# A change to a kernel

A Trainium2 kernel in raw Bass. Each change is traced through the code before it is run; then its result is given, and at the end why.

## The inputs

From the reference program:

~~~python
D_MODEL = 2048
BATCH = 1
SEQ = 256
DEPTH = 1
MIX_WIDTH = D_MODEL
FOURIER_WIDTH = MIX_WIDTH // 2
N_FOURIER_GROUPS = 4
FOURIER_GROUP_DIM = FOURIER_WIDTH // N_FOURIER_GROUPS
ATTN_WIDTH = MIX_WIDTH - FOURIER_WIDTH
HEAD_DIM = 128
N_HEADS = ATTN_WIDTH // HEAD_DIM
WINDOW_DILATIONS = ((128, 1), (512, 4), (2048, 16))
D_FF = 4 * D_MODEL
IN_WIDTH = FOURIER_WIDTH + 3 * ATTN_WIDTH
RMS_EPS = 1e-6
CTX_LEN = 256
GRID_W = 64
N_DIR = 2
MIX_WIDTH_2 = D_MODEL
GLA_HEADS = 4
GLA_WIDTH = MIX_WIDTH_2 // 2
GLA_DV = GLA_WIDTH // GLA_HEADS
GLA_DK = GLA_DV // 2
GLA_LR = 16
GLA_NORMALIZER = 16.0
MLSTM_HEADS = 4
MLSTM_WIDTH = MIX_WIDTH_2 - GLA_WIDTH
MLSTM_DV = MLSTM_WIDTH // MLSTM_HEADS
MLSTM_DK = MLSTM_DV // 2
CHUNK = 64
D_FF_2 = 128 * ((8 * D_MODEL // 3 + 127) // 128)
CONV_K = 3
EPS = 1e-6
PROJ_WIDTH = sum(PROJ_SIZES)
PROJ_SPLITS = tuple(int(s) for s in np.cumsum(PROJ_SIZES)[:-1])
_drawn_inputs = setup_inputs
def setup_inputs(seed=0):
    out = dict(first_inputs(seed))
    for name, value in second_inputs(seed + 1).items():
        if name != "x":
            out[name + "_2"] = value
    return out
def setup_inputs(seed=0):
    import zlib
    import numpy as np
    out = dict(_drawn_inputs(seed))
    spreads = {}
    factors = {'norm_mix_g': 3.703,
     'b_mod_2': 2.698,
     'gla_g_norm_2': 3.257,
     'mlstm_g_norm_2': 4.619,
     'conv_b_2': 23.508,
     'norm_mlp_g': 3.173,
     'g_norm2_2': 3.252}
    for name, (base, spread) in spreads.items():
        noise = np.random.default_rng([zlib.crc32(name.encode()), seed]).standard_normal(out[name].shape)
        drawn = base * np.exp(spread * noise) if base else spread * noise
        out[name] = __import__('jax').numpy.asarray(drawn.astype(out[name].dtype))
    for name, factor in factors.items():
        out[name] = (out[name] * factor).astype(out[name].dtype)
    return out
~~~

## The kernel

This version passes the check below. Parts that the changes do not touch are left out, as marked.

~~~python
import numpy as np
import concourse.bass as bass
from concourse import mybir
from contextlib import ExitStack
F32 = mybir.dt.float32
F32R = mybir.dt.float32r
U8 = mybir.dt.uint8
ALU = mybir.AluOpType
ACT = mybir.ActivationFunctionType
AX = mybir.AxisListType
P = 128
TOK = 256
TC = TOK // P
D = 2048
KD = D // P
# ... lines 16 to 23 left out
DV = 256
# ... lines 25 to 34 left out
NBLK = 512
# ... lines 36 to 62 left out
class Phase:
# ... lines 64 to 89 left out
    def plus_tiles(self, n, i, times=1):
        return n + i * (times * self.per_iter)
    def main_at(self, b, t):
        return self.seq0 + b * self.per_block + t
# ... lines 94 to 128 left out
        p.main0, p.blk0 = mains, blk
# ... lines 130 to 160 left out
def program(nc, t_in, gates_out, out):
    PH = plan()
    BY = {p.name: p for p in PH}
    ctx = ExitStack()
    with ctx:
# ... lines 166 to 180 left out
        uhi, ulo = u2[:, :, 0, :], u2[:, :, 1, :]
# ... lines 182 to 197 left out
        colA = at("colA", [P, 6, KD], F32, 229344 - 640)
# ... lines 199 to 215 left out
        bias = z_at("bias", [P, 512], F32, 74 * K)
# ... lines 217 to 219 left out
        tpv = z_at("tpv", [P, 2, 512], F32, 24 * K)
# ... lines 221 to 273 left out
        QZ = z_at("QZ", [P, 2, H, TOK], F32, 8 * K, True)
        KZ = z_at("KZ", [P, 2, H, TOK], F32, 16 * K, True)
        ST = z_at("ST", [P, H, TC, P], F32, 24 * K, True)
# ... lines 277 to 303 left out
        PSA = ctx.enter_context(nc.psum_tensor("PSA", [P, 8, 512], F32))
# ... lines 305 to 309 left out
        hi_done, lo_done, tile_used = sem("hi_done"), sem("lo_done"), sem("tile_used")
        acc_free = sem("acc_free")
# ... lines 312 to 320 left out
        sumsq, varr, stdd, diag_done, tp_ready, tp_val, tp_hi = (sem(n) for n in (
            "sumsq", "varr", "stdd", "diag_done", "tp_ready", "tp_val", "tp_hi"))
# ... lines 323 to 330 left out
        blk2 = {n: sem(n) for n in (
            "ws_split", "nar_ready", "nar_done", "glr_ready", "glr_done", "dec_ready", "dec_done",
            "abs_done", "row_taken", "gate_done", "gm_done", "row_ready", "suf_ready", "suf_exp", "ke_done", "st_ready",
# ... lines 334 to 340 stand in the diff
        ident = ca[:, OFF_A["ident"][0]:OFF_A["ident"][0] + P]
        def cA(name):
            a, n = OFF_A[name]
# ... lines 344 to 353 left out
        SUMMED = {"out1": 1, "dn1_3": 3, "lat": 4, "out2": 5, "dn2_2": 6}
        PARTED = ["out1", "dn1_3", "out2", "dn2_2"]
        WITH_SHIFT = [2, 3, 5]
        NARROW = {"inC": 0, "inL": 1}
        GROUPS_OF_NORMS = (slice(4, 6), slice(0, 4), slice(6, 8))
# ... lines 359 to 361 left out
        X_PIECES = (slice(0, 512), slice(512, 1024), slice(1024, D))
# ... lines 363 to 372 left out
            at_ += steps(p) * p.iters * p.blocks + (p.name == "out2")
# ... lines 374 to 399 left out
        def tp_banks(j):
            if j == 4:
                return (4, 5, 4, 5, 6, 7, 4, 5)
            if j == 1:
                return (4, 5, 6, 7, 0, 1, 2, 3)
            if j == 0:
                return (2, 3, 4, 5, 6, 7, 2, 3)
            return ((4, 5, 6, 7) if j == 2 else (0, 1, 6, 7) if j == 5 else (2, 3, 5, 7)) * 2
        block = ctx.enter_context(nc.Block())
        @block.sync
        def _(sp):
            def load(dst, src, name):
                sp.dma_start(dst, src).then_inc(ld[name], 16)
            def tile(src, p, i, q):
# ... lines 414 to 416 left out
                else:
                    sp.wait_ge(tile_used, p.plus_tiles(q + 1 - SLOTS, i))
# ... lines 419 to 475 left out
            def x_piece(n):
                cols = X_PIECES[n]
# ... lines 478 to 484 left out
            def extra(p):
# ... lines 486 to 497 left out
                if p.name == "dn1_3":
                    sp.wait_ge(mod_used, BY["inC"].mod0)
# ... lines 500 to 515 left out
                if p.name == "dn2_0":
                    sp.wait_ge(acc_free, BY["up2_0"].blk0)
# ... lines 518 to 522 left out
            for t, pieces, on_act in ((0, LAST_0, LAST_0_ACT), (1, LAST_1, LAST_1_ACT)):
                for n, (c0, c1) in enumerate(pieces):
# ... lines 525 to 528 left out
                    sp.dma_start(out[t * P:(t + 1) * P, c0:c1], h[:, t, c0:c1]).then_inc(ld["out"], 16)
            sp.wait_ge(ld["out"], 16 * (len(LAST_0) + len(LAST_1)))
        @block.tensor
        def _(pe):
# ... lines 533 to 564 left out
            def by_halves(p, i, b, nblk, inside={}):
                xh, xl = (ahi, alo) if p.name.startswith("dn") else (uhi, ulo)
                pe.wait_ge(acc_free, nblk - 1)
                for tt in range(TC):
                    s_ = slice(tt * P, (tt + 1) * P)
                    for t in range(p.per_block):
# ... lines 571 to 577 left out
                        if tt:
                            mm.then_inc(tile_used, 1)
                            if t in inside:
                                inside[t]()
                    if not tt:
                        mm.then_inc(B["last_half"], 1)
            def token_tile(p, i, b, t):
                wh, wl = weights(p, i, b, t)
                xh, xl = (ahi, alo) if p.name.startswith("dn") else (uhi, ulo)
                for kk in range(2):
                    k = 2 * t + kk
                    if k >= p.k:
                        continue
                    for tt in range(TC):
                        c = slice(kk * 512, kk * 512 + 512)
                        s_ = slice(tt * P, (tt + 1) * P)
                        mm = product(PSA[:, p.bank(b) + tt, :], xh[:, k, s_], xl[:, k, s_], wh[:, c], wl[:, c], k == 0, k == p.k - 1)
                return mm
            def fourier_tile(t):
# ... lines 597 to 599 left out
                token_tile(BY["out1"], 0, 0, t).then_inc(tile_used, 1)
            def half_transposed(ns, t):
                banks = tp_banks(5)
                pe.wait_ge(diag_done, 7 + t)
                for n in ns:
                    for kk in range(2):
                        mm = pe.matmul(PSA[:, banks[n], kk * TOK + t * P:kk * TOK + (t + 1) * P], h[:, t, (2 * n + kk) * P:(2 * n + kk + 1) * P], diag0[:, t, :],
# ... lines 607 to 612 stand in the diff
                for n in range(8):
                    pe.wait_ge(u_ready, 40 + n + 1)
                    for f in range(2):
                        wh, wl = w[2 * f + n // 4]
                        bank = p.bank(0) + f
                        ks = [(k, slice((k % 8) * P, (k % 8 + 1) * P)) for k in (2 * n, 2 * n + 1)]
                        if n == 7:
                            for k, c in ks:
                                pe.matmul(PSA[:, bank, 0:TOK], wl[:, c], uhi[:, k, :], start=False, stop=False)
                        for k, c in ks:
                            mm = pe.matmul(PSA[:, bank, :], wh[:, c], u_pair[:, k, :], start=k == 0, stop=k == KD - 1)
                            if n == 7:
                                mm.then_inc(tile_used, 1)
                        if n < 7:
                            for k, c in ks:
                                pe.matmul(PSA[:, bank, 0:TOK], wl[:, c], uhi[:, k, :], start=False, stop=False)
                    if n < 4:
                        transposes(5, (n + 4,))
            def stream(p, u0=None, a0=None, between={}, at_cut=None):
                def body(i, part):
                    first = isinstance(i, int) and i == 0
                    for b in range(p.blocks):
                        nblk = p.blk0 + b + i * p.blocks
# ... lines 636 to 645 left out
                        for t in range(NG if p.name == "out1" and new else 4 if p.name == "up2_0" and new else 0, p.per_block):
                            if t == 0 and not (isinstance(nblk, int) and nblk < 2):
                                pe.wait_ge(acc_free, nblk - 1)
# ... lines 649 to 675 left out
                            mm.then_inc(tile_used, 1)
# ... lines 677 to 679 left out
            def transposes(j, ns):
                banks = tp_banks(j)
                for n in ns:
                    if n == 0 and j not in (0, 1, 4):
                        pe.wait_ge(diag_done, 2 * [0, None, 1, 2, None, 3][j] + 2)
                    if j == 1 and n in (0, 6):
                        pe.wait_ge(acc_free, BY["up1_0"].blk0 - (n == 0))
                    elif j == 4 and n % 2 == 0:
                        pe.wait_ge(B["y_done"], n // 2 + 1)
                    if j == 4 and n in (2, 3):
                        pe.wait_ge(u_ready, 8 * j + n - 1)
                    if n == 4 and j == 4:
                        pe.wait_ge(B["mo_add"], H)
                    if j == 0 and n >= 6:
                        pe.wait_ge(u_ready, n - 5)
                    elif n >= 4 and j > 1:
                        pe.wait_ge(u_ready, 8 * j + n - 3)
                    if j == 0 and n % 2 == 0 and n < 6:
                        pe.wait_ge(ld[f"x{n // 2}"], 16)
                    for kk in range(2):
                        for t in range(TC):
                            k = 2 * n + kk
                            if j == 4:
                                src = zl[:, t, Y_BLOCKS[k // 4], (k % 4) * P:(k % 4 + 1) * P]
                            elif j == 2:
                                src = xc[:, t, k * P:(k + 1) * P]
                            else:
                                src = h[:, t, k * P:(k + 1) * P]
                            dst = PSA[:, banks[n], kk * TOK + t * P:kk * TOK + (t + 1) * P]
                            if j in (0, 1, 4):
                                mm = pe.transpose(dst, src, ident)
                            else:
                                mm = pe.matmul(dst, src, (diag1 if j == 3 else diag0)[:, t, :], start=True, stop=True)
                    mm.then_inc(tp_ready, 1)
# ... lines 714 to 716 left out
            pe.wait_ge(ld["ident"], 16)
            keep_awake(4)
            transposes(0, (0, 1))
# ... lines 720 to 726 stand in the diff
                    if g >= 1:
                        pe.wait_ge(fa_act, g)
                        pe.wait_ge(fa_dve, g)
                    for c in range(2):
                        for t in range(TC):
# ... lines 732 to 737 stand in the diff
                    if g >= 1:
                        pe.wait_ge(fb_done, g)
                    for c2 in range(2):
                        for name, freqs in (("dft_cos", slice(0, EVEN)), ("dft_nsin", slice(EVEN, TOK))):
# ... lines 742 to 756 left out
                if s < NH:
                    if s >= 1:
                        pe.wait_ge(qk_done, s)
                    for n, c0 in enumerate((1024, 2048)):
# ... lines 761 to 806 left out
            def gate_matrix_rows(x, bank):
                pe.wait_ge(B["gm_done"], x + 1)
                for kind in range(2):
                    for t in range(TC):
                        dst = PSA[0:8, bank, kind * TOK + t * P:kind * TOK + (t + 1) * P]
# ... lines 812 to 817 left out
            pe.wait_ge(acc_free, BY["inL"].blk0)
            for z in range(2):
                for t in range(TC):
                    dst = PSA[:, 2 * z + t, :]
# ... lines 822 to 828 left out
                    else:
                        pe.matmul(dst, cA("one16"), LA4(0, 1), start=True, stop=False)
                        mm = pe.matmul(dst, cA("pre"), LA4(1, 1), start=False, stop=True)
                    mm.then_inc(B["suf_ready"], 1)
            pe.wait_ge(B["mr_rev"], 1)
# ... lines 834 to 848 left out
            for n in range(8):
                z, hd = n // 4, n % 4
                if n >= 2:
                    pe.wait_ge(B["cn_done"], n - 1)
# ... lines 853 to 861 stand in the diff
                for hd in range(H):
                    for t in range(TC):
                        mm = pe.transpose(PSA[:, b0 + hd // 2, (hd % 2) * TOK + t * P:(hd % 2) * TOK + (t + 1) * P],
# ... lines 865 to 906 left out
            def gate_columns():
                pe.wait_ge(B["dg_done"], 1)
                pe.wait_ge(B["mr_rev"], 2)
# ... lines 910 to 912 left out
                mm.then_inc(B["gc_ready"], 1)
            def weights_of_head(hd):
# ... lines 915 to 918 left out
                else:
                    pe.wait_ge(B["gc_done"], 1)
                    pe.wait_ge(B["kt_exp"], 2)
                    pe.wait_ge(B["mask_done"], 1)
                    pe.wait_ge(B["hl_lo"], 1)
                for z in range(2):
# ... lines 925 to 927 left out
                    pe.matmul(diag, identr[:, :], maskr[z][:, :].unsqueeze(1).broadcast_to([P, 2, P]), start=False, stop=True).then_inc(B["arg_ready"], 1)
# ... lines 929 to 932 left out
                mm.then_inc(B["int_ready"], 1)
# ... lines 934 to 937 left out
            def head_outputs(hd, z):
# ... lines 939 to 945 left out
                else:
                    pe.wait_ge(B["mv_ones"], 1)
                for jc in range(TC):
                    dst = PSA[:, 6 + jc, 0:DV + 2]
# ... lines 950 to 954 left out
            def gated_outputs(t):
                for h2 in range(2):
                    if t == 0:
                        pe.wait_ge(B["go_done"], h2 + 1)
                    for hh in range(2):
                        hd = 2 * h2 + hh
                        dst = PSA[:, 2 + h2, hh * DV:(hh + 1) * DV]
# ... lines 962 to 968 left out
            pe.wait_ge(acc_free, BY["out2"].blk0)
# ... lines 970 to 980 left out
            pe.wait_ge(B["mt_act"], 2)
# ... lines 982 to 1016 left out
            pe.wait_ge(acc_free, BY["up2_0"].blk0)
# ... lines 1018 to 1023 left out
        def _(act):
# ... lines 1025 to 1032 left out
            def last_deviation(t):
                act.wait_ge(varr, len(SUMMED) + 1 + t)
                AF(stat[:, 6, 2 + t:3 + t], stat[:, 6, t:t + 1], ACT.Sqrt, scale=1.0 / D, bias=cst[:, 63:64]).then_inc(stdd, 1)
            def last_scaled(t, pieces, on_act):
                act.wait_ge(B["inv_done"], TC + t + 1)
                for n in on_act:
                    c0, c1 = pieces[n]
# ... lines 1040 to 1043 left out
            def evacuate(p, i, b):
# ... lines 1045 to 1047 left out
                if p.evac in ("z1", "zc", "zl"):
                    act.wait_ge(tile_used, end)
                    z = {"z1": z1[:, :, :].rearrange("p t (n c) -> p t n c", c=512), "zc": zc, "zl": zl}[p.evac]
                    if p.evac == "z1":
# ... lines 1052 to 1055 left out
                        ins.then_inc(acc_free, 1)
                        return
                    if p.evac == "zl" and nb >= 10:
                        for t in range(TC):
                            ins = AF(mv[:, t, 2 * nb - 20:2 * nb - 18, 0:DV], PSA[:, b0 + t, :].rearrange("p (e d) -> p e d", e=2), ACT.Copy)
                        ins.then_inc(acc_free, 1)
                        return
                    if p.evac == "zc" and nb >= 4:
                        for t in range(TC):
                            ins = AF(mvc[:, t, 2 * nb - 8:2 * nb - 6, 0:DV], PSA[:, b0 + t, :].rearrange("p (e d) -> p e d", e=2), ACT.Copy)
                        ins.then_inc(acc_free, 1)
# ... lines 1067 to 1069 left out
                    AF(z[:, 1, nb, :], PSA[:, b0 + 1, :], func).then_inc(acc_free, 1)
                if p.name == "dn2_2" and nb == p.blocks - 1:
# ... lines 1072 to 1074 left out
                    last_scaled(0, LAST_0, LAST_0_ACT)
                    act.wait_ge(acc_free, p.blk0 + nb + 1)
                    part_square(p.name, nb, 1)
# ... lines 1078 to 1083 stand in the diff
                    part_square(p.name, nb, 0)
                    act.wait_ge(acc_free, p.blk0 + nb + 1)
                    part_square(p.name, nb, 1)
                if p.kind == "feat":
                    low = sq[:, :].rearrange("p (f t) -> p f t", f=4) if p.evac == "up1" else vlow[:, 0:p.main // 2, :]
                    act.wait_ge(tile_used, end)
# ... lines 1090 to 1092 left out
                    else:
                        act.wait_ge(acc_free, p.blk0 + nb)
                    AF(low, PSA[:, b0:b0 + p.main // 2, TOK:2 * TOK], ACT.Copy).then_inc(low_copied, 1)
                if p.evac == "up1":
                    ab = int(p.name[4]) * 4 + nb + 1
                    act.wait_ge(acc_free, p.blk0 + nb + 1)
# ... lines 1099 to 1108 left out
            def gated_high(p, i, b):
# ... lines 1110 to 1112 left out
                if w == 2:
                    dst = ahi[:, :, :].rearrange("p (n f) t -> p n f t", f=2)[:, nb + p.dest // 2, :, :]
                else:
                    dst = ahi[:, p.dest:p.dest + 1, :]
                AF(dst, sv[:, 0:w, :], ACT.Copy).then_inc(a_hi, 1)
# ... lines 1118 to 1122 left out
            def split(p, i, b, t):
                n = p.main_at(b, t)
                w = TW
                if p.k == 11 and t == p.per_block - 1:
                    w = NBLK
                act.wait_ge(arrived[n % SLOTS], p.plus_tiles(16 * (n // SLOTS + 1), i, 2))
                AF(whi[:, n % SLOTS, 0:w], raw[:, n % SLOTS, 0:w], ACT.Copy).then_inc(hi_done, 1)
# ... lines 1130 to 1140 left out
            def gates(x, part):
# ... lines 1142 to 1146 left out
                else:
                    AF(TM[:, :], TM[:, :], ACT.Ln, bias=1.0).then_inc(B["abs_done"], 1)
# ... lines 1149 to 1159 left out
            def mods_all_used():
                act.wait_ge(mod_used, BY["out2"].mod0)
# ... lines 1162 to 1208 left out
            def deviation(s):
# ... lines 1210 to 1213 left out
                AF(stat[:, s, 2:4], stat[:, s, 0:2], ACT.Sqrt, scale=1.0 / D, bias=cst[:, 63:64]).then_inc(stdd, 1)
# ... lines 1215 to 1223 left out
                    AF(junk[:, :] if src is xc else sqx[:, t, :], src[:, t, :], ACT.Square, accum_out=stat[:, s, t:t + 1]).then_inc(sumsq, 1)
                deviation(s)
            def transposes_hi(j, A, Bc, ns=range(8)):
# ... lines 1227 to 1238 stand in the diff
                return modT[:, n * KD:(n + 1) * KD, who]
            def start():
                act.wait_ge(c_done, 1)
                AF(stat[:, 7, 3:4], cst[:, 63:64], ACT.Identity)
                act.wait_ge(ld["vec"], 16)
            def mix1():
                for s in range(NH + 3):
                    g = s // 2
                    if s % 2 == 0 and g < NG:
                        act.wait_ge(fa_ready, 2 * g + 1)
# ... lines 1249 to 1254 stand in the diff
                            act.wait_ge(fc_ready, g)
                        halves = PSA[:, 2, :].rearrange("p (c k) -> p c k", c=2)
                        AF(nv[:, :, :], halves[:, :, EVEN:TOK], ACT.Copy)
                        AF(re[:, :, 0:EVEN:P], halves[:, :, 0:EVEN:P], ACT.Copy).then_inc(fb_act, 1)
                    g = s // 2 - 1
                    if s % 2 == 0 and 0 <= g < NG:
                        act.wait_ge(fc_ready, g + 1)
                        AF(uhi[:, 2 * g:2 * g + 2, :], PSA[:, 3, :], ACT.Copy).then_inc(fc_hi, 1)
# ... lines 1263 to 1268 left out
                    if 0 <= hd < NH:
                        act.wait_ge(neg_max, hd + 1)
                        for t in range(TC):
                            AF(lg[:, hd % 2, t, :], lg[:, hd % 2, t, :], ACT.Exp, bias=astat[:, hd, t:t + 1],
# ... lines 1273 to 1277 left out
                            act.wait_ge(o_ready, hd - 1)
                        AF(pT[:, hd % 2, :, :], PSA[:, 6, :], ACT.Copy).then_inc(pt_done, 1)
                    hd = s - 3
# ... lines 1281 to 1287 stand in the diff
            def norm_2(t):
                if t:
                    act.wait_ge(acc_free, BY["up2_0"].blk0)
                else:
                    act.wait_ge(h_part, PARTED.index("out2") * 4 + 4)
# ... lines 1293 to 1298 stand in the diff
                act.wait_ge(ld["ws"], 16)
                AF(wsh[:, :, :], wsr[:, :, :], ACT.Copy).then_inc(B["ws_split"], 1)
            def context_states():
                act.wait_ge(B["w_arg"], 1)
                AF(rows[:, 5, :], rows[:, 4, :], ACT.Exp, bias=mctx[:, 1:2]).then_inc(B["mr_exp"], 1)
# ... lines 1304 to 1306 left out
                for n in range(4):
                    act.wait_ge(B["st_ready"], n + 1)
                    AF(S0[:, n // 2, 2 * (n % 2):2 * (n % 2) + 2, :], PSA[:, n, :], ACT.Copy).then_inc(B["st_done"], 1)
# ... lines 1310 to 1312 left out
            def masks():
                AF(hl[:, :, :, :].rearrange("p z h c -> p (z h c)"), ident[0:40, 0:1].broadcast_to([40, 10 * P]), ACT.Copy, scale=0.0).then_inc(B["hl_zero"], 1)
# ... lines 1315 to 1317 left out
                for z in range(2):
                    ins = AF(maskr[z][:, :], cA("inc_b" if z else "inc_f"), ACT.Copy, scale=-16.0 * NEG, bias=NEG)
                ins.then_inc(B["mask_done"], 1)
            def row_highs():
                act.wait_ge(B["w_arg"], 2)
                AF(gate_max[:, 0, :], row_end, ACT.Exp, scale=-1.0)
                AF(gate_exp[:, :], row_max, ACT.Exp, bias=mctx[:, 0:1]).then_inc(B["mr_exp"], 1)
                act.wait_ge(B["mr_exp"], 2)
                act.wait_ge(B["hl_zero"], 1)
                AF(hl[0:8, 0, 1:3, :].rearrange("p h c -> p (h c)"), row_max, ACT.Copy)
                AF(hl[0:8, 0, 3:5, :].rearrange("p h c -> p (h c)"), gate_exp[:, :], ACT.Copy)
                AF(hl[0:8, 0, 0, :], row_max[:, P:TOK], ACT.Copy).then_inc(B["hl_hi"], 1)
                AF(hl[0:8, 1, 0:2, :].rearrange("p h c -> p (h c)"), gate_exp[:, ::-1], ACT.Copy)
                AF(hl[0:8, 1, 2:4, :].rearrange("p h c -> p (h c)"), row_max[:, ::-1], ACT.Copy)
                AF(hl[0:8, 1, 4, :], row_max[:, TOK - 1:P - 1:-1], ACT.Copy).then_inc(B["hl_hi"], 1)
            def heads2():
# ... lines 1334 to 1345 left out
                def head_weights(hd):
                    for z in range(2):
                        r = 2 * hd + z
                        act.wait_ge(B["arg_ready"], r + 1)
                        if r >= 3:
                            act.wait_ge(B["mo_ready"], r - 2)
                        for t in range(TC):
                            c = (slice(0, 2), slice(2, 3))[t] if z == 0 else (slice(0, 1), slice(1, 3))[t]
                            ins = AF(WW[:, r % 3, c, :], PSA[:, z, 0:384].rearrange("p (h c) -> p h c", h=3)[:, c, :], ACT.Exp,
                                     bias=gcol[:, 0, z, t, 4 * z + hd:4 * z + hd + 1])
# ... lines 1356 to 1373 left out
                def take_far(lev):
# ... lines 1375 to 1378 left out
                    dst = ST[:, :, :, :].rearrange("p e t j -> p (e t) j")
# ... lines 1380 to 1383 left out
                for z in range(2):
                    act.wait_ge(B["cum_ready"], z + 1)
                    AF(EA[:, z, :, :], PSA[:, 6 - 2 * z:8 - 2 * z, :], ACT.Exp, scale=1.0 / 16.0).then_inc(B["cum_done"], 1)
# ... lines 1387 to 1396 left out
                act.wait_ge(B["mt_ready"], 1)
                AF(mqT[:, :, :], PSA[:, 6:8, :], ACT.Copy).then_inc(B["mt_act"], 1)
                act.wait_ge(B["mt_ready"], 2)
                AF(mkT[:, :, :], PSA[:, 4:6, :], ACT.Copy, scale=DK ** -0.5).then_inc(B["mt_act"], 1)
# ... lines 1401 to 1405 left out
                act.wait_ge(B["gc_done"], 1)
# ... lines 1407 to 1512 left out
        def _(dve):
            ch = Chain(dve, dve_step)
            TT, TS, STT, CP = dve.tensor_tensor, dve.tensor_scalar, dve.scalar_tensor_tensor, dve.tensor_copy
            def evacuate(p, i, b):
# ... lines 1517 to 1531 left out
                if p.name == "dn2_2" and nb == p.blocks - 1:
                    cols = slice(nb * NBLK, (nb + 1) * NBLK)
# ... lines 1534 to 1550 left out
                elif p.evac == "gres":
# ... lines 1552 to 1564 left out
                    if p.name == "dn2_2":
# ... lines 1566 to 1569 left out
                        cols = slice(nb * NBLK, (nb + 1) * NBLK)
# ... lines 1571 to 1582 left out
            def last_norm(t, pieces, on_act):
# ... lines 1584 to 1588 left out
                for n, (c0, c1) in enumerate(pieces):
                    if n not in on_act:
                        TS(h[:, t, c0:c1], hg[:, t, c0:c1], stat[:, 6, 2 + t:3 + t], None, ALU.mult).then_inc(B["fin_done"], 1)
# ... lines 1592 to 1619 left out
            def gated_low(p, i, b):
# ... lines 1621 to 1629 left out
                TT(dl, sv[:, 0:w, :], dh, ALU.subtract).then_inc(a_ready, 1)
# ... lines 1631 to 1640 left out
            def evacuate_low(p, i, b):
# ... lines 1642 to 1644 left out
                TT(alo[:, :, :].rearrange(f4, f=4)[:, nb, :], sq[:, :], ahi[:, :, :].rearrange(f4, f=4)[:, nb, :],
                   ALU.subtract).then_inc(a_ready, 1)
            def split(p, i, b, t):
                n = p.main_at(b, t)
                w = TW
                if p.k == 11 and t == p.per_block - 1:
                    w = NBLK
                dve.wait_ge(hi_done, p.main0 + b * p.per_block + t + 1 + i * p.per_iter)
                TT(wlo[:, n % SLOTS, 0:w], raw[:, n % SLOTS, 0:w], whi[:, n % SLOTS, 0:w], ALU.subtract).then_inc(lo_done, 1)
            def mod_sum(p, i, b, j, who, vectors):
# ... lines 1655 to 1658 left out
                if who == 0:
                    dve.wait_ge(mod_here[m % 2], p.counted(16 * (m // 2 + 1), i, 8 * p.mods_per_iter))
                    dve.wait_ge(c_silu, {"inL": 2, "out2": 3}.get(p.name, 1))
# ... lines 1662 to 1677 left out
            def low_rank_weights():
                dve.wait_ge(B["ws_split"], 2)
                TT(wl3[64:80, :, :], wlr[64:80, :, :], wl_high[64:80, :, :], ALU.subtract).then_inc(B["ws_low"], 1)
# ... lines 1681 to 1697 left out
            def gates_end(x):
                dve.wait_ge(B["abs_done"], x + 1)
                STT(LA[:, :], LA[:, :], 0.0, TM[:, :], ALU.min, ALU.subtract).then_inc(B["gate_done"], 1)
# ... lines 1701 to 1704 left out
            def stream(p, first, between={}, early=0, rest={}):
                def body(i, part):
                    for b in range(p.blocks):
                        for t in range(p.per_block):
# ... lines 1709 to 1736 left out
                            if p.name == "out2" and (i, b, t) == (1, 1, 0):
                                add_biases(BY["up2_0"].mod0, BEFORE_OUT2, NMODCH, 1).then_inc(gate2_done, 1)
# ... lines 1739 to 1746 left out
            def summed(s):
                c = list(SUMMED.values()).index(s)
                dve.wait_ge(sq_part, 8 * (c + 1))
                dve.tensor_reduce(stat[:, s, 0:2], part[:, :, :], axis=AX.X, op=ALU.add).then_inc(varr, 1)
# ... lines 1751 to 1753 left out
            def diagonals(s, where):
                for t in range(TC):
                    TS(where[:, t, :], ident, stat[:, s, 2 + t:3 + t], None, ALU.mult).then_inc(diag_done, 1)
            def transposes_lo(j, A, Bc, ns=range(8)):
                buf = tpy if j == 2 else tpv
                banks = tp_banks(j)
# ... lines 1760 to 1769 stand in the diff
                        dve.wait_ge(u_ready, 8 * j + n - 1)
# ... lines 1771 to 1781 stand in the diff
                    ins.then_inc(tp_val, 1)
                    if j == 5:
# ... lines 1784 to 1786 left out
                if Bc is not None and j != 5:
                    shifted(ns[-1])
            def modulated(n, scale, who, g):
                m = modT[:, scale * KD:(scale + 1) * KD, who]
                ch.link(STT(colA[:, n, :], m, 1.0, v_(g), ALU.add, ALU.mult))
                return colA[:, n, :]
            def shift(n, who):
                return modT[:, n * KD:(n + 1) * KD, who]
# ... lines 1795 to 1797 left out
            def mix1():
                dve.wait_ge(ld["cb"], LOADED)
                for s in range(NH + 3):
                    if s == 0:
                        ch.link(STT(bias[:, :], cB("dist"), -(2.0 ** (-8.0 / NH)), cB("logcount"), ALU.mult, ALU.add))
                    g = s // 2
                    if s % 2 == 0 and g < NG:
                        dve.wait_ge(fa_ready, 2 * g + 2)
# ... lines 1806 to 1811 stand in the diff
                        TT(re[:, :, 1:P], inner, nv[:, :, :], ALU.add)
                        TT(re[:, :, TOK - 1:P:-1], inner, nv[:, :, :], ALU.subtract).then_inc(fb_done, 1)
                    g = s // 2 - 1
                    if s % 2 == 0 and 0 <= g < NG:
                        dve.wait_ge(fc_hi, g + 1)
                        TT(ulo[:, 2 * g:2 * g + 2, :], PSA[:, 3, :], uhi[:, 2 * g:2 * g + 2, :], ALU.subtract).then_inc(fc_lo, 1)
                    hd = s - 1
                    if 0 <= hd < NH:
# ... lines 1820 to 1823 left out
                        ch.link(STT(L, PSA[:, 5, :], DH ** -0.5, bias[:, :], ALU.mult, ALU.add))
                        dve.tensor_reduce(astat[:, hd, 0:2], L, axis=AX.X, op=ALU.max, negate=True).then_inc(neg_max, 1)
                        if hd + 1 < NH:
                            ch.link(STT(bias[:, :], cB("dist"), -(2.0 ** (-8.0 * (hd + 2) / NH)), cB("logcount"), ALU.mult, ALU.add))
                        dve.wait_ge(exp_done, 2 * hd + 2)
                        ch.link(dve.reciprocal(astat[:, hd, 4:6], astat[:, hd, 2:4]))
                        for t in range(TC):
                            ins = TS(lg[:, hd % 2, t, :], lg[:, hd % 2, t, :], astat[:, hd, 4 + t:5 + t], None, ALU.mult)
                        ins.then_inc(prob_done, 1)
                    hd = s - 3
# ... lines 1834 to 1840 stand in the diff
                for t in ts:
                    STT(h[:, t, :], h[:, t, :], stat[:, s, 2 + t:3 + t], gfin1[:, :], ALU.mult, ALU.mult).then_inc(after, 1)
            def narrow_split():
                dve.wait_ge(B["ws_split"], 1)
                TT(wsl[:, :, :], wsr[:, :, :], wsh[:, :, :], ALU.subtract).then_inc(B["ws_low"], 1)
            def norm_mlp():
                transposes_lo(1, v_("g_mlp"), None)
            def mlp_scale():
                summed(1)
                dve.wait_ge(varr, list(SUMMED.values()).index(1) + 1)
                ch.link(TS(stat[:, 1, 2:4], stat[:, 1, 0:2], 1.0 / D, eps, ALU.mult, ALU.add))
                ch.link(dve.reciprocal(stat[:, 1, 2:4], stat[:, 1, 2:4]))
            def gate_rows_sum(x, rows, bank):
# ... lines 1854 to 1856 left out
                ch.link(dve.tensor_tensor_scan(rows[:, 2, :], rows[:, 1, :], rows[:, 3, :], 0.0, ALU.add, ALU.add))
            def gate_rows(part):
                if part == 1:
# ... lines 1860 to 1867 left out
                    TT(row_end, gate_max[:, 0, :], row_end, ALU.add).then_inc(B["w_arg"], 1)
                else:
                    dve.wait_ge(B["mr_exp"], 2)
                    CP(row_end, gate_max[:, 0, ::-1]).then_inc(B["mr_rev"], 1)
                    dve.wait_ge(B["hl_hi"], 2)
# ... lines 1873 to 1877 left out
                    TT(hl[32:40, 1, 4, :], row_max[:, TOK - 1:P - 1:-1], hl[0:8, 1, 4, :], ALU.subtract).then_inc(B["hl_lo"], 1)
            def context_states():
# ... lines 1880 to 1886 left out
                TS(mctx[:, 1:2], mctx[:, 0:1], -1.0, None, ALU.mult).then_inc(B["w_arg"], 1)
                dve.wait_ge(B["mr_exp"], 1)
                CP(rows[:, 6, :], rows[:, 5, ::-1]).then_inc(B["mr_rev"], 1)
# ... lines 1890 to 1899 left out
            def heads2():
                STf = ST[:, :, :, :].rearrange("p e t j -> p (e t) j")
                def first_queries(half):
                    dst = QZ[:, :, 2 * half:2 * half + 2, :].rearrange("p y e t -> p y (e t)")
                    src = gqT[:, 2 * half:2 * half + 2, :].rearrange("p e t -> p (e t)").unsqueeze(1).broadcast_to([P, 2, ONE // 2])
                    TT(dst, src, GL[1][:, ::-1, half * (ONE // 2):(half + 1) * (ONE // 2)], ALU.mult).then_inc(B["qe_done"], 1)
# ... lines 1906 to 1943 left out
                def gate_columns():
                    dve.wait_ge(B["gc_ready"], 1)
                    CP(gcol[:, :, :, :, :], PSA[:, 0, 0:64]).then_inc(B["gc_done"], 1)
                def value_ones():
                    dve.memset(mv[:, :, :, DV:DV + 2], 1.0).then_inc(B["mv_ones"], 1)
                dve.wait_ge(B["gqt_ready"], 1)
                TS(gqT[:, :, :], PSA[:, 0:2, :], DK ** -0.5, None, ALU.mult).then_inc(B["gqt_dve"], 1)
# ... lines 1951 to 1956 left out
                STT(STf, PSA[:, 0:2, :].rearrange("p b (c j) -> p (b c) j", j=P), 2.0, diag, ALU.mult, ALU.mult).then_inc(B["dg_done"], 1)
# ... lines 1958 to 1965 left out
                def weigh_head(hd):
                    for z in range(2):
# ... lines 1968 to 1970 left out
                        dve.wait_ge(B["int_ready"], hd + 1)
# ... lines 1972 to 1982 left out
                def backward_output(hd):
                    ch.link(denominators(hd, 1))
                    dve.wait_ge(B["mo_out"], hd + 1)
                    for jc in range(TC):
                        dst = zl[:, jc, (1 if hd < 2 else 7), (hd % 2) * DV:(hd % 2 + 1) * DV]
                        ins = STT(dst, PSA[:, 6 + jc, 0:DV], hden[:, 1, jc, 1:2], dst, ALU.mult, ALU.add)
                    ins.then_inc(B["mo_add"], 1)
                def scales(x):
                    dve.wait_ge(B["ss_done"], (4, 14, 16)[x])
                    c = GROUPS_OF_NORMS[x]
                    TS(rst[:, 0, :, c], rst[:, 0, :, c], 1.0 / DV, eps, ALU.mult, ALU.add).then_inc(B["rs_var"], 1)
# ... lines 1994 to 2071 left out
            def first_split(t):
                split(BY["out2"], 0, 0, t)
            def norm_2(t):
                p = BY["out2"]
                cols = slice(3 * NBLK, 4 * NBLK)
                if t:
                    dve.wait_ge(tile_used, p.plus_tiles(p.main_at(1, p.per_block - 1) + 1, 1))
                else:
                    modulated(5, 4, 0, "g_n2")
                    dve.wait_ge(B["last_half"], 1)
                ch = Chain(dve, evac_step, E0["out2"] + 3 + t)
                ch.link(TT(gtmp[:, t, :], PSA[:, p.bank(1) + t, :], gtb[:, cols], ALU.mult))
                TT(h[:, t, cols], gtmp[:, t, :], h[:, t, cols], ALU.add).then_inc(acc_free if t else h_part, 1)
                dve.wait_ge(sq_part, 31 + t)
                dve.tensor_reduce(stat[:, 5, t:t + 1], part[:, t, :], axis=AX.X, op=ALU.add).then_inc(varr, 1)
                dve.wait_ge(stdd, 5 + t)
                dve.reciprocal(stat[:, 5, 2 + t:3 + t], stat[:, 5, 2 + t:3 + t]).then_inc(B["inv_done"], 1)
                dve.wait_ge(B["inv_done"], t + 1)
                TS(diag0[:, t, :], ident, stat[:, 5, 2 + t:3 + t], None, ALU.mult).then_inc(diag_done, 1)
            def out2():
                transposes_lo(5, colA[:, 5, :], shift(3, 0))
            interlude = {"in1": mix1, "inC": context_states, "inL": heads2, "out2": out2}
            def context_diagonals():
                add_biases(BY["inC"].mod0, 0, FOR_BOTH, 2)
                add_biases(BY["inC"].mod0, FOR_BOTH, FOR_BOTH + FOR_MLP, 1)
# ... lines 2097 to 2237 left out
~~~

## The check

Each version is built for the chip and then run in the instruction-level simulator with its race detector on. The run must end, and the outputs must be finite and agree with the reference within bounds. A version can fail by a data race, a semaphore race, a deadlock, NaN or inf, wrong values, a read of memory that it has not written, or a refusal by the build. The simulator fills memory that was never written with NaN and refuses most reads of bytes that still belong to an earlier tile.

## Change 1, to the kernel above

~~~diff
--- before.py
+++ after.py
@@ -334,7 +334,7 @@
             "st_done", "w_arg", "wc_ready", "wk_done", "mvc_ones", "cn_ready", "cn_done", "gqt_ready", "gqt_act",
             "gqt_dve", "dg_ready", "dg_done", "cum_ready", "cum_done", "k_upd", "ka_done", "qe_done", "lv_ready",
             "lv_done", "far_done", "kt_ready", "kt_exp", "kt_done", "s1_ready", "s1_done", "go_ready", "go_done",
-            "last_half", "mt_ready", "mt_act", "mr_exp", "mr_rev", "gc_ready", "gc_done", "mv_ones", "hl_zero", "hl_hi", "hl_lo", "mask_done", "arg_ready", "int_ready",
+            "last_half", "half_ready", "half_high", "half_value", "mt_ready", "mt_act", "mr_exp", "mr_rev", "gc_ready", "gc_done", "mv_ones", "hl_zero", "hl_hi", "hl_lo", "mask_done", "arg_ready", "int_ready",
             "w_act", "qi_done", "ms_ready", "sw_done", "mo_ready", "den_done", "mo_out", "mo_add", "ss_done", "rs_var", "rs_std", "ws_low",
             "y_done", "fin_done", "fin_act", "inv_done")}
         B = blk2
@@ -607,6 +607,8 @@
                                        start=True, stop=True)
                     if t == TC - 1:
                         mm.then_inc(tp_ready, 1)
+                    elif n == 0:
+                        mm.then_inc(B["half_ready"], 1)
             def between_transposes(p):
                 w = [weights(p, 0, 0, t) for t in range(4)]
                 half_transposed(range(4), 1)
@@ -720,7 +722,7 @@
             keep_awake(5)
             stream(BY["in1"], u0=0, between={(0, t): lambda t=t: transposes(0, (2 * t + 2, 2 * t + 3)) for t in range(3)})
             pe.wait_ge(ld["cb"], LOADED)
-            pe.wait_ge(acc_free, BY["out1"].blk0)
+            pe.wait_ge(acc_free, BY["out1"].blk0 - 1)
             for s in range(NH + 3):
                 g = s // 2
                 if s % 2 == 0 and g < NG:
@@ -732,6 +734,8 @@
                             mm = pe.matmul(PSA[:, c, 0:TOK], z1[:, t, g * 256 + c * P:g * 256 + (c + 1) * P],
                                            cB("dft_half")[:, t * TOK:(t + 1) * TOK], start=t == 0, stop=t == 1)
                         mm.then_inc(fa_ready, 1)
+                if s == 1:
+                    pe.wait_ge(acc_free, BY["out1"].blk0)
                 if s % 2 == 1 and g < NG:
                     pe.wait_ge(fa_act, g + 1)
                     pe.wait_ge(fa_dve, g + 1)
@@ -853,9 +857,10 @@
                 for t in range(TC):
                     mm = pe.matmul(PSA[:, 4 + n % 2, 0:DV + 2], WK[:, 2 * z + t, hd * DK:(hd + 1) * DK], mvc[:, t, hd, :], start=t == 0, stop=t == 1)
                 mm.then_inc(B["cn_ready"], 1)
+            pe.wait_ge(B["st_done"], 4)
+            transposes(3, (0, 1))
             pe.wait_ge(B["cn_done"], 8)
-            pe.wait_ge(B["st_done"], 4)
-            transposes(3, range(4))
+            transposes(3, (2, 3))
             stream(BY["inL"], u0=24, between={**rest_of_transposes(BY["inL"], 3), **narrow_parts(1)},
                    at_cut=lambda part: gate_matrix_rows(1, 6) if part == 1 else None)
             def token_decay(z, b0):
@@ -1078,6 +1083,7 @@
                     last_deviation(1)
                     last_scaled(1, LAST_1, LAST_1_ACT)
                 elif p.name == "out2" and nb == 3:
+                    first_half_high()
                     norm_2(1)
                 elif p.name in SUMMED:
                     act.wait_ge(h_part, PARTED.index(p.name) * 4 + nb + 1)
@@ -1227,12 +1233,13 @@
                 banks = tp_banks(j)
                 for n in ns:
                     act.wait_ge(tp_ready, 8 * j + n + 1)
+                    c0 = P if j == 5 and n == 0 else 0
                     if A is None:
                         ins = AF(uhi[:, 2 * n:2 * n + 2, :], PSA[:, banks[n], :], ACT.Copy)
                     else:
                         for kk in range(2):
                             k = 2 * n + kk
-                            ins = AF(uhi[:, k, :], PSA[:, banks[n], kk * TOK:(kk + 1) * TOK], ACT.Identity,
+                            ins = AF(uhi[:, k, c0:TOK], PSA[:, banks[n], kk * TOK + c0:(kk + 1) * TOK], ACT.Identity,
                                      scale=A[:, k:k + 1], bias=Bc[:, k:k + 1] if Bc is not None else 0.0)
                     ins.then_inc(tp_hi, 1)
             def shift(n, who):
@@ -1249,6 +1256,8 @@
                         if g >= 2:
                             act.wait_ge(fb_ready, g - 1)
                         AF(AB[:, g % 2, 0, :], PSA[:, 0, 0:TOK], ACT.Copy).then_inc(fa_act, 1)
+                    if s == 6:
+                        split(BY["out1"], 0, 0, 0)
                     if s % 2 == 1 and g < NG:
                         act.wait_ge(fb_ready, g + 1)
                         if g >= 1:
@@ -1281,7 +1290,7 @@
                     if 0 <= hd < NH:
                         act.wait_ge(o_ready, hd + 1)
                         AF(uhi[:, 8 + hd, :], PSA[:, 7, 0:TOK], ACT.Copy).then_inc(o_hi, 1)
-                    for t in {6: (0,), 7: (1,), 8: (2,), 9: (3, 4), 10: (5, 6)}.get(s, ()):
+                    for t in {7: (1,), 8: (2,), 9: (3, 4), 10: (5, 6)}.get(s, ()):
                         split(BY["out1"], 0, 0, t)
             def norm_mlp():
                 transposes_hi(1, v_("g_mlp"), None)
@@ -1293,6 +1302,14 @@
                 part_square("out2", 3, t)
                 act.wait_ge(varr, 4 + t)
                 AF(stat[:, 5, 2 + t:3 + t], stat[:, 5, t:t + 1], ACT.Sqrt, scale=1.0 / D, bias=cst[:, 63:64]).then_inc(stdd, 1)
+            def first_half_high():
+                p = BY["out2"]
+                act.wait_ge(tile_used, p.plus_tiles(p.main_at(1, 0) + 1, 1))
+                act.wait_ge(B["half_ready"], 1)
+                A, Bc = colA[:, 5, :], shift(3, 0)
+                for k in range(2):
+                    ins = AF(uhi[:, k, 0:P], PSA[:, tp_banks(5)[0], k * TOK:k * TOK + P], ACT.Identity, scale=A[:, k:k + 1], bias=Bc[:, k:k + 1])
+                ins.then_inc(B["half_high"], 1)
             def transposes_2():
                 transposes_hi(5, colA[:, 5, :], shift(3, 0))
             def narrow_split():
@@ -1760,10 +1777,19 @@
                 v0 = 8 * WITH_SHIFT.index(j) if Bc is not None else 0
                 def shifted(n):
                     dve.wait_ge(tp_val, v0 + n + 1)
+                    c0 = P if j == 5 and n == 0 else 0
                     for kk in range(2):
                         k = 2 * n + kk
-                        ins = TS(ulo[:, k, :], buf[:, n % 2, kk * TOK:(kk + 1) * TOK], Bc[:, k:k + 1], None, ALU.add)
+                        ins = TS(ulo[:, k, c0:TOK], buf[:, n % 2, kk * TOK + c0:(kk + 1) * TOK], Bc[:, k:k + 1], None, ALU.add)
                     ins.then_inc(u_ready, 1)
+                if j == 5:
+                    dve.wait_ge(B["half_high"], 1)
+                    for k in range(2):
+                        ins = STT(buf[:, 0, k * TOK:k * TOK + P], PSA[:, banks[0], k * TOK:k * TOK + P], A[:, k:k + 1], uhi[:, k, 0:P], ALU.mult, ALU.subtract)
+                    ins.then_inc(B["half_value"], 1)
+                    dve.wait_ge(B["half_value"], 1)
+                    for k in range(2):
+                        TS(ulo[:, k, 0:P], buf[:, 0, k * TOK:k * TOK + P], Bc[:, k:k + 1], None, ALU.add)
                 for n in ns:
                     dve.wait_ge(tp_hi, 8 * j + n + 1)
                     if Bc is not None and n >= 2:
@@ -1771,11 +1797,12 @@
                     if A is None:
                         TT(ulo[:, 2 * n:2 * n + 2, :], PSA[:, banks[n], :], uhi[:, 2 * n:2 * n + 2, :], ALU.subtract).then_inc(u_ready, 1)
                         continue
+                    c0 = P if j == 5 and n == 0 else 0
                     for kk in range(2):
                         k = 2 * n + kk
-                        cols = slice(kk * TOK, (kk + 1) * TOK)
+                        cols = slice(kk * TOK + c0, (kk + 1) * TOK)
                         dst = ulo[:, k, :] if Bc is None else buf[:, n % 2, cols]
-                        ins = STT(dst, PSA[:, banks[n], cols], A[:, k:k + 1], uhi[:, k, :], ALU.mult, ALU.subtract)
+                        ins = STT(dst, PSA[:, banks[n], cols], A[:, k:k + 1], uhi[:, k, c0:TOK], ALU.mult, ALU.subtract)
                     if Bc is None:
                         ins.then_inc(u_ready, 1)
                         continue
@@ -1806,6 +1833,8 @@
                         if g >= 2:
                             dve.wait_ge(fb_ready, g - 1)
                         CP(AB[:, g % 2, 1, :], PSA[:, 1, 0:TOK]).then_inc(fa_dve, 1)
+                    if s == 6:
+                        split(BY["out1"], 0, 0, 0)
                     if s % 2 == 1 and g < NG:
                         dve.wait_ge(fb_act, g + 1)
                         inner = PSA[:, 2, :].rearrange("p (c k) -> p c k", c=2)[:, :, 1:P]
@@ -1834,7 +1863,7 @@
                     if 0 <= hd < NH:
                         dve.wait_ge(o_hi, hd + 1)
                         TT(ulo[:, 8 + hd, :], PSA[:, 7, 0:TOK], uhi[:, 8 + hd, :], ALU.subtract).then_inc(o_lo, 1)
-                    for t in {6: (0,), 7: (1,), 8: (2,), 9: (3, 4), 10: (5, 6)}.get(s, ()):
+                    for t in {7: (1,), 8: (2,), 9: (3, 4), 10: (5, 6)}.get(s, ()):
                         split(BY["out1"], 0, 0, t)
             def final(s, after, ts=range(TC)):
                 dve.wait_ge(ld["gf"], 16)
~~~

### Trace

1. The hunks, in order.
- Adds semaphores `half_ready`, `half_high`, `half_value`.
- `half_transposed`: increments `half_ready` after the `n == 0`, `t == 0` matmuls into bank `tp_banks(5)[0]`.
- TensorE before mix1: the `acc_free` wait drops from `BY["out1"].blk0` to `blk0 - 1`.
- TensorE mix1: the full `blk0` wait returns at `s == 1`.
- TensorE context part: `transposes(3, (0, 1))` moves ahead of `cn_done >= 8`.
- ScalarE `evacuate`: `first_half_high()` is called ahead of `norm_2(1)`.
- `transposes_hi`: for `j == 5`, `n == 0` only columns `P:TOK` of `uhi[:, 0:2]`.
- ScalarE mix1: `split(out1, 0, 0, 0)` moves earlier within `s == 6` (two hunks).
- New `first_half_high`: reads PSA bank 0, writes `uhi[:, k, 0:P]`.
- `transposes_lo`: a new `j == 5` block on bank 0, `tpv`, `ulo[:, k, 0:P]`; `shifted` and the STT narrow to `c0`.
- VectorE mix1: the same move of `split` (two hunks).

2. The banks of `j == 5`. `tp_banks(5)` is `(0, 1, 6, 7) * 2`, so `banks[0] = 0`. For `n == 0`, `t == 0` the matmuls write bank 0 columns 0:128 (`kk = 0`) and 256:384 (`kk = 1`). For `t == 1` they write columns 128:256 and 384:512 of the same bank, on all 128 partitions. `between_transposes` calls `half_transposed(range(4), 1)`, whose only own wait is `pe.wait_ge(diag_done, 7 + t)`, that is 8.

3. ScalarE's early read. `first_half_high` reads `PSA[:, 0, k*TOK : k*TOK + P]`, columns 0:128 and 256:384, after `half_ready >= 1`, which rides on the second `t == 0` matmul. The Trainium skill, "PSUM — Partial Sum Buffer", states that matmuls complete in program order, so both are done. Can TensorE's `t == 1` writes collide with this read? They need `diag_done >= 8`, from VectorE `norm_2(1)`, which waits `stdd >= 6`, from ScalarE `norm_2(1)`, which follows `first_half_high`. The Identity activations precede that Sqrt on ScalarE, and its increment fires at its own completion; the chain gives a plausible order.

4. ScalarE's early write of `uhi[:, 0:2, 0:P]`. The last out2 block runs in `by_halves`: `tt == 0` reads `uhi[:, k, 0:P]`, and `tile_used` is incremented only under `if tt:`. The wait `tile_used >= main_at(1, 0) + 1` at iteration 1 is met by the first `tt == 1` tile, which comes after every `tt == 0` matmul. The `tt == 1` tiles read columns `P:TOK` only. This write is closed by that wait. The call site of `half_transposed(..., 0)` is left out; since ScalarE `norm_2(1)` follows, `half_ready` must come before `diag_done = 8`, and `t == 0` needs only 7.

5. VectorE's early read. `out2()` is the interlude after the out2 stream and calls `transposes_lo(5, ...)`. VectorE's `norm_2(1)` ends with
`TS(diag0[:, t, :], ...).then_inc(diag_done, 1)`, bringing the count to 8.
Then the new block runs:
`dve.wait_ge(B["half_high"], 1)`, already met since step 3, and
`STT(buf[:, 0, ...], PSA[:, banks[0], k*TOK : k*TOK + P], ...)` for `k = 0, 1`.
Is `norm_2(1)` on VectorE ahead of the interlude? It waits on `tile_used` of the last out2 block and supplies `acc_free` for that block, so it belongs to the stream's evacuation. Were it after the interlude, the loop's `tp_hi >= 41` would need `tp_ready >= 41`, which needs `diag_done >= 8`; the passing version would not end. So it is ahead.

6. The two streams released by one increment. When `diag_done` reaches 8, TensorE starts `half_transposed(range(4), 1)`, and its first two matmuls write bank 0, columns 128:256 and 384:512. At the same moment VectorE issues two STT reads of bank 0, columns 0:128 and 256:384. What orders them? VectorE waits only for `half_high`, which says nothing of the `t == 1` matmuls; the wait `tp_hi >= 41` comes after the new block. TensorE waits for neither `half_value` nor any later VectorE increment in `half_transposed`; `half_value` is waited on by VectorE alone. Lines 1784 to 1786 are left out but lie inside the later loop and were not changed. The Trainium skill, "PSUM — Partial Sum Buffer", states that two engines on one bank and quadrant collide even at disjoint columns. The TensorE write and the VectorE read of bank 0 are unordered on every schedule, and close in time.

7. The rest of the new VectorE block. `A[:, k:k+1]` and `Bc[:, k:k+1]` are pointer scalars in SBUF; the STT has one PSUM tensor input, which is legal. `half_value` guards the read of `tpv[:, 0, ...]` by the TS. The TS writes of `ulo[:, k, 0:P]` carry no increment, but `shifted(0)` follows on the same engine and increments `u_ready` to 41. Columns are complementary: `c0 = 128` gives 128:256 and 384:512 in `buf`, and `n == 2` reuses slot 0 after `u_ready >= 41`. Values match the earlier formula.

8. `colA[:, 5, :]` read earlier by ScalarE. It is written by `modulated(5, 4, 0, "g_n2")` in VectorE `norm_2(0)`, ahead of `diag_done = 7`; `half_ready` follows that count through TensorE. The shift column of `modT` is written in lines left out.

9. The `acc_free` relaxation. At `s == 0` TensorE writes banks 0 and 1 and reads `z1[:, t, 0:256]`, from the first in1 block. With `blk0 - 1`, only the last in1 block may be unevacuated. Does it sit in banks 0 and 1? `p.bank` is left out. The `s < NH` head part at `s == 0` reads columns from 1024 and 2048 and writes banks that are also left out. The wait at `s == 1` precedes the bank 2 writes. This place cannot be settled from the printed lines.

10. The `transposes(3, (0, 1))` move. `tp_banks(3)` is `(2, 3, 5, 7) * 2`, so `n = 0, 1` write banks 2 and 3. The `cn` matmuls use banks `4 + n % 2`, so 4 and 5; `n == 2` writes bank 5 and stays after `cn_done >= 8`. ScalarE's reads of banks 0 to 3 are covered by `st_done >= 4`, still ahead. `diag_done >= 6` is waited inside; where VectorE produces it is left out.

11. The `split` move. It stays in `s == 6` and the order 0, 1, 2 is unchanged, so `hi_done` and `lo_done` counts hold. ScalarE waits on `arrived`, a DMA gated by `tile_used` of in1 tiles, all finished before mix1. VectorE waits on `hi_done`, which ScalarE reaches after its `fa_act` copy at `s == 6`; that needs nothing VectorE does later in `s == 6`, so no cycle arises.

12. Weighing. Steps 3, 4, 7, 8, 10 and 11 close. Step 9 is a possible earlier hazard, and would be of the same kind. Step 6 is the definite fault: the new STT reads of bank 0 run unordered against TensorE's `t == 1` matmuls into the same bank. A pass would require the detector to look only at bytes, since the columns are disjoint. The forecast is a data race, in the form of a PSUM bank conflict on bank 0.

Verdict before the run: it fails with a data race (chance of passing: 22 in 100).

### Result

The version failed with a data race.

~~~text
PsumBankConflict: PSUM bank conflict (core 0): PE WRITE(PSA) and the earlier DVE READ(PSA) both use PSUM bank 0, partitions 0-31, and nothing orders them: the earlier instruction is DVE instruction #1150 and engine PE is only synchronized with DVE instructions through #1148.
Prior Instruction I-18478 : DVE TensorScalarPtr out=[dt.float32@tpv_78_set+256:[[1024, 128], [1, 128]]] in=[dt.float32@PSA_set+256:[[4096, 128], [1, 128]], dt.float32@colA_63_set+81:[[96, 128], [1, 1]], dt.float32r@u2_52_set+512:[[8192, 128], [1, 128]]] op0=AluOpType.mult reverse0=False op1=AluOpType.subtract reverse1=False apply_transpose=False is_tensor_scalar_addr=False is_scalar_tensor_tensor=True is_tensor_tensor_scan=False negate_second_output=False  update:S[half_value]++1
Current Instruction I-10224 :  PE Matmult wait:S[diag_done]>=8 out=[dt.float32@PSA_set+128:[[4096, 128], [1, 128]]] in=[dt.float32@diag0_65_set+128:[[256, 128], [1, 128]], dt.float32@h_53_set+2048:[[4096, 128], [1, 128]]] start_tensor_calc=True stop_tensor_calc=True tile_size=(128, 128) tile_position=(0, 0) 
~~~

## Trying a fix

Step 6 found this. The PE write `PSA_set+128`, waiting only on `diag_done` >= 8, is its `t == 1` matmul; DVE #1150 is the `k == 1` early STT that increments `half_value`. TensorE must await that increment before `half_transposed` writes bank 0 for `t == 1`.

~~~diff
--- before.py
+++ after.py
@@ -602,4 +602,6 @@
                 banks = tp_banks(5)
                 pe.wait_ge(diag_done, 7 + t)
+                if t == TC - 1:
+                    pe.wait_ge(B["half_value"], 1)
                 for n in ns:
                     for kk in range(2):
~~~

`half_value` comes after both early STT reads, and VectorE issues them after `half_high`, so the wait orders both engines' early reads before the `t == 1` writes. The new risk is a deadlock, but the message shows both STTs issued with PE synchronized only through #1148, so they need none of those writes. The count is one increment. Steps 9 and 10 concern earlier phases that the run apparently got through; a later hidden fault remains possible. Chance of passing: 88 in 100.

The patched version passed the check.

The pass confirms that the `half_value` wait orders both early reads before the `t == 1` writes, and that it brings no deadlock; the patched version was not run on a chip. It cures the fault and keeps every hunk. Given up is the overlap of those reads with these matmuls. "TensorE must await that increment" is too strong: the reads could instead precede the `diag_done` increment in VectorE's `norm_2(1)`. No run tested the other hunks alone.

## Why change 1 failed

The Trainium skill, "PSUM — Partial Sum Buffer", gives the rule: two engines on one bank and quadrant collide even at disjoint columns, raising `PSUM_COLLISION` and giving readers wrong data. On a chip the two accesses could overlap in time and do so (not run). In the earlier kernel VectorE read bank 0 for `j == 5` only after its `tp_hi` wait, hence after the `t == 1` matmuls.

The trace in hindsight. The forecast was right, and for the right cause. Step 6 decided it, and it holds. The result settles step 12's doubt: for two engines on one PSUM bank and quadrant, the detector checks banks, not bytes. Step 9's possible second fault, the `blk0 - 1` wait, stands in the patched version too and passed in the simulator; it rested on the left-out `p.bank`. Steps 4, 8 and 10 rested in part on left-out lines, and step 5 inferred the position of `norm_2(1)`, which the message's #1148 and #1150 support. Step 3 called its order only plausible, but the chain it lists does order that ScalarE read before the `t == 1` matmuls, through `stdd` and `diag_done`. The `half_value` wait orders it a second time, since VectorE waits on `half_high` first.

To carry over. When a change adds or moves an access to a PSUM bank, find every access that another engine makes to the same bank and quadrant near it, and check that a wait orders the two, whichever comes first. For an early read ahead of matmuls, an increment that the matmuls wait for must come after the read has completed. Disjoint columns in one bank and quadrant give no protection.
